# A change to a kernel

A Trainium2 kernel in raw Bass. Each change is traced through the code before it is run; then its result is given, and at the end why.

## The inputs

From the reference program:

~~~python
D_MODEL = 1024
BATCH = 1
SEQ = 512
DEPTH = 2
DEC_BATCH = 8
DEC_SEQ = 1
PAST_LEN = 2048
PAGE_SIZE = 128
N_A = DEPTH // 2
N_B = DEPTH - N_A
PLE_DIM = 256
EPS = 1e-6
GLA_HEADS = 4
GLA_DK = D_MODEL // 2
GLA_DV = D_MODEL
GLA_HK = GLA_DK // GLA_HEADS
GLA_HV = GLA_DV // GLA_HEADS
GATE_RANK = 16
GATE_NORM = 16.0
CHUNK = 64
GLA_IN = 2 * GLA_DK + 2 * GLA_DV + GATE_RANK
SB_HEADS = 16
SB_HD = D_MODEL // SB_HEADS
SB_WIDTH = SB_HEADS * SB_HD
Q_BLOCK = 128
SB_BIAS_INIT = -8.0
kernel_name = 'yoco_gla_stickbreaking_step'
_drawn_inputs = setup_inputs
def setup_inputs(seed: int = 0) -> dict:
    key = jax.random.key(seed)
    ks = jax.random.split(key, 24)
    n_pages = PAST_LEN // PAGE_SIZE
    n_pool = (DEC_BATCH * n_pages * 5) // 4
    def nrm(k, shape, scale=1.0):
        return jax.random.normal(k, shape, jnp.float32) * scale
    perm = jax.random.permutation(ks[5], n_pool)[:DEC_BATCH * n_pages]
    page_table = perm.reshape(DEC_BATCH, n_pages).astype(jnp.int32)
    return {
        'x_prompt': nrm(ks[0], (BATCH, SEQ, D_MODEL)),
        'x_sample': nrm(ks[1], (DEC_BATCH, DEC_SEQ, D_MODEL)),
        'state_gla': nrm(ks[2], (N_A, DEC_BATCH, GLA_HEADS, GLA_HK, GLA_HV), 0.3),
        'cache_k': nrm(ks[3], (n_pool, PAGE_SIZE, SB_HEADS, SB_HD)),
        'cache_v': nrm(ks[4], (n_pool, PAGE_SIZE, SB_HEADS, SB_HD)),
        'page_table': page_table,
        'p_prompt': nrm(ks[6], (DEPTH, BATCH, SEQ, PLE_DIM)),
        'p_sample': nrm(ks[7], (DEPTH, DEC_BATCH, DEC_SEQ, PLE_DIM)),
        'g_pre': 1.0 + nrm(ks[8], (DEPTH, D_MODEL), 0.05),
        'w_ple_gate': nrm(ks[9], (DEPTH, D_MODEL, D_MODEL), D_MODEL ** -0.5),
        'w_ple_up': nrm(ks[10], (DEPTH, PLE_DIM, D_MODEL), 0.5 * PLE_DIM ** -0.5),
        'g_ple': 1.0 + nrm(ks[11], (DEPTH, D_MODEL), 0.05),
        'gla_w_in': nrm(ks[12], (N_A, D_MODEL, GLA_IN), D_MODEL ** -0.5),
        'gla_w_gk2': nrm(ks[13], (N_A, GATE_RANK, GLA_DK), GATE_RANK ** -0.5),
        'gla_b_gk': nrm(ks[14], (N_A, GLA_DK), 0.1),
        'gla_g_out': 1.0 + nrm(ks[15], (N_A, GLA_HV), 0.05),
        'gla_w_out': nrm(ks[16], (N_A, GLA_DV, D_MODEL), 0.5 * GLA_DV ** -0.5),
        'g_kv': 1.0 + nrm(ks[17], (D_MODEL,), 0.05),
        'w_kv': nrm(ks[18], (D_MODEL, 2 * SB_WIDTH), D_MODEL ** -0.5),
        'sb_w_in': nrm(ks[19], (N_B, D_MODEL, 2 * SB_WIDTH), D_MODEL ** -0.5),
        'sb_bias': SB_BIAS_INIT + nrm(ks[22], (N_B, SB_HEADS), 0.3),
        'sb_w_out': nrm(ks[20], (N_B, SB_WIDTH, D_MODEL), 0.5 * SB_WIDTH ** -0.5),
        'g_final': 1.0 + nrm(ks[21], (D_MODEL,), 0.05),
    }
def setup_inputs(seed=0):
    import zlib
    import numpy as np
    out = dict(_drawn_inputs(seed))
    spreads = {}
    factors = {'cache_k': 8.0,
     'cache_v': 7.744,
     'g_ple': 8.0,
     'gla_g_out': 4.168,
     'sb_w_in': 8.0,
     'sb_bias': 8.0,
     'sb_w_out': 7.562}
    for name, (base, spread) in spreads.items():
        noise = np.random.default_rng([zlib.crc32(name.encode()), seed]).standard_normal(out[name].shape)
        drawn = base * np.exp(spread * noise) if base else spread * noise
        out[name] = __import__('jax').numpy.asarray(drawn.astype(out[name].dtype))
    for name, factor in factors.items():
        out[name] = (out[name] * factor).astype(out[name].dtype)
    return out
~~~

## The kernel

This version passes the check below. Parts that the changes do not touch are left out, as marked.

~~~python
import concourse.bass as bass
from concourse import mybir
from contextlib import ExitStack
F32 = mybir.dt.float32
F32R = mybir.dt.float32r
BF16 = mybir.dt.bfloat16
I32 = mybir.dt.int32
ALU = mybir.AluOpType
ACT = mybir.ActivationFunctionType
AX = mybir.AxisListType
P = 128
D = 1024
KT = D // P
NP_TOK = 512
NS = 8
T = NP_TOK + NS
H2 = T // 2
TB = NP_TOK // P
# ... lines 19 to 25 left out
SH, HD = 16, 64
NPG = 16
# ... lines 28 to 31 left out
SV = HV // P
# ... lines 33 to 47 left out
S_STAGES = (("qk", 8), ("v", 8), ("g", 8), ("wo", 8), ("up", 2), ("ple", 8), ("q1", 8))
# ... lines 49 to 51 left out
S_BANK = {"qk": 2, "v": 6, "g": 2, "wo": 5, "up": 6, "ple": 7, "q1": 5}
# ... lines 53 to 135 left out
        self.engine, self.sem, self.n = engine, sem, 0
# ... lines 137 to 144 left out
def build(nc, x_prompt, x_sample, state_gla, cache_k, cache_v, page_table, p_prompt, p_sample,
# ... lines 146 to 148 left out
    with ExitStack() as ctx:
# ... lines 150 to 162 left out
        hT = new("hT", [P, KT, T])
# ... lines 164 to 172 left out
        ident = new("ident", [P, P])
        ones = new("ones", [P, P])
# ... lines 175 to 192 left out
        ossq, ort, orstd = (new(n, [P, GH * TB]) for n in ("ossq", "ort", "orstd"))
# ... lines 194 to 203 left out
        hsA, hsB = new("hsA", [P, SV, P]), new("hsB", [P, SV, P])
# ... lines 205 to 221 left out
        gkT = new("gkT", [P, GH, NP_TOK])
# ... lines 223 to 238 left out
        xin = at("xin", [P, TB, D], F32, off_phase)
# ... lines 240 to 282 left out
        bank = [pp[i // 2][:, i % 2, :] for i in range(8)]
# ... lines 284 to 293 left out
        def S(name):
            if name not in sems:
                sems[name] = ctx.enter_context(nc.semaphore(name))
            return sems[name]
# ... lines 298 to 340 left out
        def _(sp):
# ... lines 342 to 364 left out
            def load_block(i):
                name, k = S_BLOCKS[i]
                w, c0 = {"qk": (gla_w_in[0], 0), "v": (gla_w_in[0], 1024), "g": (gla_w_in[0], 2048), "wo": (gla_w_out[0], 0),
# ... lines 368 to 381 left out
            def load_page(n):
# ... lines 383 to 385 left out
                if s == 8 and SLOT_TURN[NSB + n] == 1:
                    sp.wait_ge(S("sq_summed"), 3 * KT)
# ... lines 388 to 390 left out
            def query_everywhere(b):
# ... lines 392 to 395 left out
                sp.dma_start(qb[:, b % 2, :], q_rows[b:b + 1, :].to_broadcast([P, D])).then_inc(S(f"qb_in{b % 2}"), 16)
# ... lines 397 to 428 left out
        def _(pool):
            own = Steps(pool, S("pool_steps"))
            own.then(nc.gpsimd.memset(ident[:], 0.0))
            nc.gpsimd.affine_select(out=ident[:], in_=ident[:], compare_op=ALU.not_equal, fill=1.0, base=0,
                                    pattern=[[-1, P]], channel_multiplier=1).then_inc(S("ident"), 1)
# ... lines 434 to 436 left out
            nc.gpsimd.memset(ones[:], 1.0)
# ... lines 438 to 449 left out
            nc.gpsimd.tensor_copy(raw_pair(0)[:, :, 0:P].rearrange("p k (g t) -> p k g t", t=SW)[:, :, :, 0:RANK],
                                  wgk[:].unsqueeze(2).to_broadcast([P, KT, GH, RANK])).then_inc(S("gk_raw"), 1)
# ... lines 452 to 455 left out
            nc.gpsimd.tensor_copy(identb[:], ident[:])
# ... lines 457 to 462 left out
            def sum_squares(n):
                if n % KT == KT - 1:
                    return
                pool.wait_ge(S("sq"), n + 1)
# ... lines 467 to 474 left out
            def multiply_pages(job):
                for n in pages_at(job):
                    if on_pool(n):
# ... lines 478 to 480 left out
                        nc.gpsimd.tensor_tensor(slot[s][:], slot[s][:], qb[:, (n // NPG) % 2, :],
                                                ALU.mult).then_inc(S("k_mul_pool"), 1)
# ... lines 483 to 495 left out
        def _(act):
# ... lines 497 to 509 left out
            def split_hi(j):
# ... lines 511 to 522 left out
                nc.scalar.copy(hi, raw).then_inc(S("w_hi"), 1)
                if j % 2 == 0 and j and j != PHASES["K"][0]:
                    load_pair(p + 1)
            def x_hi(n, src):
                g = x_gain(n)
                dst = x_whole(n) if n // KT in xn else x_parts(n)[0]
                if g is None:
                    nc.scalar.copy(dst, src).then_inc(S("x_hi"), 1)
                else:
                    nc.scalar.activation(dst, src, ACT.Copy, scale=g).then_inc(S("x_hi"), 1)
            def square(n, src):
                if n >= 3 * KT + 2:
                    norm, tile = (n - 2) // KT - 3, (n - 2) % KT
                    if tile == KT - 1:
                        act.wait_ge(S("ss_mm"), norm + 1)
                    else:
                        act.wait_ge(S("sq_added"), (KT - 1) * norm + tile + 1)
                elif n >= 2:
                    act.wait_ge(S("sq_summed"), n - 1)
                nc.scalar.activation(work[:, n % 2, 0:tokens_of((0, 2, 3, 5, 6)[n // KT])], src, ACT.Square).then_inc(S("sq"), 1)
            def rms(i):
                if i < 3:
                    act.wait_ge(S("sq_summed"), KT * (i + 1))
                else:
                    act.wait_ge(S("ss_mm"), i - 2)
                t = NP_TOK if i < 2 else T
                if i < 2:
                    own.then(nc.scalar.activation(rstd[:, 0:t], bank[7], ACT.Ln, bias=epsc[:], scale=1.0 / D))
                else:
                    own.then(nc.scalar.activation(halves(rstd[:]), pp[3][:, :, 0:H2], ACT.Ln, bias=epsc[:], scale=1.0 / D))
                nc.scalar.activation(rstd[:, 0:t], rstd[:, 0:t], ACT.Exp, scale=-0.5).then_inc(S("r_root"), 1)
            def sigmoid_tile(n, src, dst):
                nc.scalar.activation(dst, src, ACT.Sigmoid).then_inc(S("sigm"), 1)
            def s_square(i, src):
                nc.scalar.activation(sgS[:], src, ACT.Square, accum_out=ssq[:, i:i + 1]).then_inc(S("s_sq"), 1)
            def s_root(i, src, n):
                nc.scalar.activation(srt[:, i:i + 1], src, ACT.Sqrt, bias=epsc[:], scale=1.0 / n).then_inc(S("s_sqrt"), 1)
            for e in range(2):
                act.dma_start(xin[:, :, e * 512:(e + 1) * 512], x_prompt[0].rearrange("(b p) d -> p b d", p=P)[:, :, e * 512:(e + 1) * 512]
                              ).then_inc(S(f"x_in{e}"), 16)
            act.dma_start(wgk[:, :, :], gla_w_in[0].rearrange("(k p) n -> p k n", p=P)[:, :, 3072:3072 + RANK]).then_inc(S("wgk_in"), 16)
            load_pair(1)
            act.wait_ge(S("consts"), 1)
            act.wait_ge(S("gcol_t"), 1)
            nc.scalar.copy(gcol[:], bank[7][:, 0:NVEC]).then_inc(S("gcol"), 1)
            act.wait_ge(S("xs_in"), 16 * 5)
            s_square(0, xs[:])
            act.wait_ge(S("bias_mm"), 1)
            s_root(0, sC[:, 320:321], D)
            nc.scalar.copy(biasbc[:], sC[:, 416:416 + SH])
            nc.scalar.activation(nbiasbc[:], sC[:, 416:416 + SH], ACT.Copy, scale=-1.0)
# ... lines 574 to 584 stand in the diff
            own.then(nc.scalar.activation(deS[:], dzS[:], ACT.Abs))
            own.then(nc.scalar.activation(deS[:], deS[:], ACT.Exp, scale=-1.0))
            nc.scalar.activation(deS[:], deS[:], ACT.Ln, bias=1.0).then_inc(S("s_ln"), 1)
            split_hi(3)
            act.wait_ge(S("s_dz"), 2)
            nc.scalar.activation(deS[:], dzS[:], ACT.Exp, scale=1 / GATE_NORM).then_inc(S("s_dec"), 1)
            def state_out(h):
                act.wait_ge(S("s_new"), (h + 1) * 2 * GH)
                act.dma_start(st_sample[0].rearrange("b h k v -> k (b h) v")[:, h * 2 * GH:(h + 1) * 2 * GH, :],
                              s0[:, h * 2 * GH:(h + 1) * 2 * GH, :]).then_inc(S("ss_out"), 16)
            act.wait_ge(S("gk_mm"), GH)
            for h in range(2):
                nc.scalar.activation(gkT[:, h, :], bank[4 + h], ACT.Identity, bias=gcol[:, BGK + h:BGK + h + 1]).then_inc(S("gk_half"), 1)
            split_hi(4)
            split_hi(5)
            state_out(0)
            split_hi(6)
            state_out(1)
            split_hi(7)
            state_out(2)
            def decays_size():
                act.wait_ge(S("gk_out"), GH // 2)
                act.wait_ge(S("ss_out"), 16 * GH)
                for h in range(GH):
                    own.did(nc.scalar.activation(gE[h], gkT[:, h, :], ACT.Abs))
                own.wait()
                for h in range(GH):
                    own.did(nc.scalar.activation(gE[h], gE[h], ACT.Exp, scale=-1.0))
            def decays_ln():
                own.wait()
                for h in range(GH):
                    nc.scalar.activation(gE[h], gE[h], ACT.Ln, bias=1.0).then_inc(S("gk_ln"), 1)
            def decays_exp(h):
                act.wait_ge(S("gk_d"), h + 1)
                nc.scalar.activation(dec[:, h, :], gkT[:, h, CH - 1:NP_TOK:CH], ACT.Exp, scale=1 / GATE_NORM)
                nc.scalar.activation(gE[h], gkT[:, h, :], ACT.Exp, scale=1 / GATE_NORM)
                own.did(nc.scalar.activation(gD[h], gD[h], ACT.Exp, scale=1 / GATE_NORM))
                own.wait()
                nc.scalar.activation(gkT[:, h, :], gkT[:, h, :], ACT.Exp, scale=-1 / GATE_NORM).then_inc(S("gk_e"), 1)
# ... lines 624 to 630 left out
            own.then(nc.scalar.activation(sgS[:], sB[:, HV:2 * HV], ACT.Square, accum_out=ssq[:, 1:2]))
# ... lines 632 to 641 left out
            nc.scalar.copy(upS[:], sA["up"]).then_inc(S("s_up"), 1)
# ... lines 643 to 651 left out
            def sum_page(job):
                for n in filter(on_act, pages_at(job - 1)):
                    act.wait_ge(S("k_mul_pool"), pool_pages(n + 1))
                    b = n // NPG
                    for h in range(SH):
                        part = slot[SLOT_OF[NSB + n]][:, h * HD:(h + 1) * HD]
                        ins = nc.scalar.activation(part, part, ACT.Copy,
                                                   accum_out=zall[:, n % NPG, b * SH + h:b * SH + h + 1])
                    ins.then_inc(S("k_act"), 1)
            def v_rows(u):
# ... lines 662 to 664 left out
                nc.scalar.copy(vtok[:, :, u * P:(u + 1) * P], bank[4].rearrange("p (b n) -> p b n", b=TB)).then_inc(S("v_out"), 1)
# ... lines 666 to 672 left out
            def o_copies(h):
                act.dma_start(st_prompt[0, 0, h], states[:, NCH - 1, :]).then_inc(S("st_out"), 16)
                act.wait_ge(S("o_mm"), h + 1)
                for b in range(TB):
                    own.did(nc.scalar.activation(work[:, b // 2, (b % 2) * HV:(b % 2 + 1) * HV], o_block(b), ACT.Square,
                                                 accum_out=ossq[:, TB * h + b:TB * h + b + 1]))
                nc.scalar.copy(qT[:, h, :], bank[6])
                nc.scalar.copy(kT[:, h, :], bank[7]).then_inc(S("o_out"), 1)
            def o_rms(h):
                own.wait()
                cols = slice(TB * h, TB * h + TB)
                own.then(nc.scalar.activation(ort[:, cols], ossq[:, cols], ACT.Ln, bias=epsc[:], scale=1.0 / HV))
# ... lines 685 to 689 left out
            for u in range(8):
# ... lines 691 to 697 left out
                if u == 7:
# ... lines 699 to 702 left out
                    for i in range(4):
                        x_hi(KT + i, gT[:, i, :])
# ... lines 705 to 708 left out
                if u % 2 == 0:
# ... lines 710 to 713 left out
                    nc.scalar.copy(kdtok[:, h % 2].rearrange("p b n -> p (b n)"), bank[4]).then_inc(S("kd_out"), 1)
# ... lines 715 to 717 left out
            for i in range(4, KT - 2):
                x_hi(KT + i, gT[:, i, :])
# ... lines 720 to 723 left out
            for i in range(KT - 2, KT):
                x_hi(KT + i, gT[:, i, :])
            def embedding(c, n, dst, src):
                act.wait_ge(S("pt"), n)
                nc.scalar.copy(dst[:, c, 0:NP_TOK], src).then_inc(S("p_out"), 1)
# ... lines 729 to 733 left out
            for u in range(8):
# ... lines 735 to 738 left out
                x_hi(2 * KT + u, hT[:, u, 0:NP_TOK])
                square(KT + u, hT[:, u, 0:NP_TOK])
# ... lines 741 to 745 left out
            for u in range(8):
# ... lines 747 to 752 left out
                x_hi(3 * KT + u, hT[:, u, :])
                square(2 * KT + u, hT[:, u, :])
# ... lines 755 to 760 left out
            def kv_tile(t):
# ... lines 762 to 768 left out
                nc.scalar.copy(dst, bank[4].rearrange("p (b n) -> p b n", b=TB))
                if t % 4 == 0 and t:
                    act.wait_ge(S("kv_ss"), 16 * (t // 4))
                nc.scalar.copy(sqacc[0:NS, (t % 4) * P:(t % 4 + 1) * P], bank[5][0:NS, 0:P]).then_inc(S("kv_out"), 1)
# ... lines 773 to 788 left out
            def sample_weights_out(g):
                act.wait_ge(S("a_t"), g + 1)
                nc.scalar.copy(zs[:, g * 16 * ZC:(g + 1) * 16 * ZC].rearrange("p (n k h) -> p n k h", k=3, h=SH)[:, :, 0:3:2],
# ... lines 792 to 804 left out
            def pair_queries(i):
# ... lines 806 to 809 left out
                nc.scalar.copy(qz[i % 4][0:HD, 0, :], q1T[0:HD, i, :])
                nc.scalar.copy(qz[i % 4][HD:P, 1, :], q1T[HD:P, i, :]).then_inc(S("qz"), 1)
            for i in range(24):
                j = PHASES["g1"][0] + i
                if i < 8:
# ... lines 815 to 822 left out
                    if i >= 4:
                        x_hi(4 * KT + 2 * i - 8, hT[:, 2 * i - 8, :])
                        x_hi(4 * KT + 2 * i - 7, hT[:, 2 * i - 7, :])
# ... lines 826 to 841 left out
            def head_weights(h):
# ... lines 843 to 845 left out
                nc.scalar.copy(pat[h % 2][:, 1024:1280], bank[1][:, 256:512])
                nc.scalar.copy(pat[h % 2][:, 512:1024], bank[4])
                nc.scalar.copy(pat[h % 2][:, 0:512], bank[3]).then_inc(S("at_act"), 1)
# ... lines 849 to 862 left out
            for i in range(KT):
                x_hi(5 * KT + i, g1T[:, i, :])
            for u in range(8):
# ... lines 866 to 868 left out
                if u == 0:
                    for c in range(2):
                        embedding(c, 3 + c, pT1, bank[4 + c])
                        nc.scalar.copy(pT1[:, c, NP_TOK:T], bank[6 + c][:, 0:NS]).then_inc(S("p_out"), 1)
                x_hi(6 * KT + u, hT[:, u, :])
                square(3 * KT + u, hT[:, u, :])
            for u in range(8):
# ... lines 876 to 883 left out
                if u:
                    k = u - 1
                    act.wait_ge(S("yt_t"), k + 1)
                    nc.scalar.copy(ystage[:, :, k * P:(k + 1) * P], bank[6].rearrange("p (b n) -> p b n", b=TB))
                    nc.scalar.copy(ysrow[:, k * P:(k + 1) * P], bank[7][0:NS, 0:P]).then_inc(S("y_out"), 1)
                act.wait_ge(S("h_new"), 8 + u + 1)
                square(4 * KT + u, hT[:, u, :])
# ... lines 891 to 902 left out
        def _(dve):
# ... lines 904 to 910 left out
            def x_lo(n, src):
                dve.wait_ge(S("x_hi"), n + 1)
                hi, lo = x_parts(n)
                g = x_gain(n)
                if g is None:
                    nc.vector.tensor_tensor(lo, src, hi.bitcast(F32), ALU.subtract).then_inc(S("x_ready"), 1)
                else:
                    nc.vector.scalar_tensor_tensor(lo, src, g, hi.bitcast(F32), ALU.mult,
                                                   ALU.subtract).then_inc(S("x_ready"), 1)
            def product_of(j):
                m = tiles_through(j) - 1
                dve.wait_ge(S("mm"), m + 1)
                if wide(j):
                    return pp[m % 2][:, :, 0:H2], halves
                return bank[banks_of(j)[0]], lambda ap: ap[:, 0:NP_TOK]
            def normed(j, dst):
                src, like = product_of(j)
                nc.vector.tensor_tensor(like(dst), src, like(rstd[:]), ALU.mult).then_inc(S("evac"), 1)
            def recip(i):
                dve.wait_ge(S("r_root"), i + 1)
            def s_recip(i):
                dve.wait_ge(S("s_sqrt"), i + 1)
                nc.vector.reciprocal(srstd[:, i:i + 1], srt[:, i:i + 1]).then_inc(S("s_rstd"), 1)
                dve.wait_ge(S("s_rstd"), i + 1)
            def s_stationary(dst, g0):
                gain = (gcol[:, g0:g0 + 2].unsqueeze(2).unsqueeze(3).to_broadcast([P, SV, GH, SW]) if g0 == GOUT else
                        gcol[:, g0:g0 + KT].rearrange("p (g v) -> p v g", v=SV).unsqueeze(3).to_broadcast([P, SV, GH, SW]))
                nc.vector.tensor_tensor(dst[:].rearrange("p v (g t) -> p v g t", g=GH), by_feature(sB[:, 0:HV]), gain,
                                        ALU.mult).then_inc(S("s_hs"), 1)
            nc.vector.memset(xs[:], 0.0).then_inc(S("s_zero"), 1)
            nc.vector.memset(psS[:], 0.0).then_inc(S("s_zero"), 1)
            dve.wait_ge(S("bias_in"), 16)
            nc.vector.tensor_copy(biasrow[0:1, SH:P].rearrange("o (b h) -> o b h", h=SH),
                                  biasrow[0:1, 0:SH].unsqueeze(1).to_broadcast([1, NS - 1, SH])).then_inc(S("bias_row"), 1)
            dve.wait_ge(S("gcol"), 1)
            dve.wait_ge(S("s_t"), 1)
            s_stationary(hsA, 0)
# ... lines 948 to 958 stand in the diff
            nc.vector.tensor_scalar(lrS[:], sB[0:SW, 336:336 + RANK], srstd[0:SW, 0:1], None, ALU.mult).then_inc(S("s_qk"), 1)
            dve.wait_ge(S("s_used"), S_DONE["qk"])
            rows = sA["qk"]
            nc.vector.tensor_scalar(qkS[:, 0:HK], rows[:, 0:HK], srstd[:, 0:1], HK ** -0.5, ALU.mult,
                                    ALU.mult).then_inc(S("s_qk"), 1)
            nc.vector.tensor_scalar(qkS[:, HK:2 * HK], rows[:, HK:2 * HK], srstd[:, 0:1], None, ALU.mult).then_inc(S("s_qk"), 1)
# ... lines 965 to 970 stand in the diff
            dve.wait_ge(S("s_t"), 2)
            nc.vector.tensor_copy(lrT[:], sB[0:RANK, 352:352 + SW]).then_inc(S("s_lrt"), 1)
            nc.vector.tensor_tensor(qmask[:], sB[:, 0:P].rearrange("p (h t) -> p h t", h=GH).unsqueeze(2).to_broadcast([P, GH, NS, SW]),
                                    mb[:].unsqueeze(1).to_broadcast([P, GH, NS, SW]), ALU.mult).then_inc(S("s_qmask"), 1)
            split_lo(2)
            dve.wait_ge(S("s_gk"), 1)
            nc.vector.tensor_tensor(dzS[:], sC[:, 384:384 + GH * NS].rearrange("p (h b) -> p h b", h=GH),
                                    gcol[:, BGK:BGK + GH].unsqueeze(2).to_broadcast([P, GH, NS]), ALU.add).then_inc(S("s_dz"), 1)
            dve.wait_ge(S("s_ln"), 1)
            nc.vector.scalar_tensor_tensor(dzS[:], dzS[:], 0.0, deS[:], ALU.min, ALU.subtract).then_inc(S("s_dz"), 1)
            dve.wait_ge(S("s_used"), S_DONE["v"])
            nc.vector.tensor_scalar(vS[:], sA["v"], srstd[:, 0:1], None, ALU.mult).then_inc(S("s_v"), 1)
            split_lo(3)
            def q_out(h):
                src, like = product_of(PHASES["q"][0] + h)
                nc.vector.scalar_tensor_tensor(qT[:, h, :], src, HK ** -0.5, like(rstd[:]), ALU.mult, ALU.mult).then_inc(S("evac"), 1)
            def sample_states(b):
                dve.wait_ge(S("s_outer"), (b // 2 + 1) * 2 * GH)
                for h in range(GH):
                    n = b * GH + h
                    nc.vector.scalar_tensor_tensor(s0[:, n, :], s0[:, n, :], deS[:, h, b:b + 1],
                                                   bank[4 + h][:, b % 2 * HV:(b % 2 + 1) * HV], ALU.mult, ALU.add).then_inc(S("s_new"), 1)
            q_out(0)
            dve.wait_ge(S("gk_mm"), GH)
            for h in range(2, GH):
                nc.vector.tensor_scalar(gkT[:, h, :], bank[4 + h], gcol[:, BGK + h:BGK + h + 1], None, ALU.add).then_inc(S("gk_out"), 1)
            split_lo(4)
            q_out(1)
            split_lo(5)
            dve.wait_ge(S("s_dec"), 1)
            dve.wait_ge(S("s0_in"), 16)
            sample_states(0)
            sample_states(1)
            q_out(2)
            split_lo(6)
            sample_states(2)
# ... lines 1007 to 1011 left out
            def decays_sum(h):
                g = gkT[:, h, :]
# ... lines 1014 to 1018 left out
                own.then(nc.vector.tensor_tensor_scan(g, chmask[:], g, 0.0, ALU.mult, ALU.add))
                chunks = g.rearrange("p (c n) -> p c n", n=CH)
                nc.vector.tensor_tensor(gD[h].rearrange("p (c n) -> p c n", n=CH),
                                        chunks[:, :, CH - 1:CH].to_broadcast([P, NCH, CH]), chunks,
                                        ALU.subtract).then_inc(S("gk_d"), 1)
            def decayed(h):
                dve.wait_ge(S("gk_e"), h + 1)
                nc.vector.tensor_tensor(qT[:, h, :], qT[:, h, :], gE[h], ALU.mult)
                nc.vector.tensor_tensor(gkT[:, h, :], gkT[:, h, :], kT[:, h, :], ALU.mult)
                nc.vector.tensor_tensor(kT[:, h, :], kT[:, h, :], gD[h], ALU.mult).then_inc(S("kdec"), 1)
            dve.wait_ge(S("s_sig"), 1)
            nc.vector.scalar_tensor_tensor(gS[:], sA["g"], srstd[:, 0:1], sgS[:], ALU.mult, ALU.mult).then_inc(S("s_gs"), 1)
# ... lines 1031 to 1034 left out
            nc.vector.scalar_tensor_tensor(ogS[:], sB[:, HV:2 * HV], srstd[:, 1:2], gS[:], ALU.mult, ALU.mult).then_inc(S("s_og"), 1)
# ... lines 1036 to 1043 left out
            s_stationary(hsA, 16)
# ... lines 1045 to 1051 left out
            own.then(nc.vector.tensor_tensor(sgS[:], sgS[:], upS[:], ALU.mult))
# ... lines 1053 to 1058 left out
            nc.vector.tensor_copy(hT[:, :, NP_TOK:T].rearrange("p (g v) t -> p v g t", v=SV),
                                  by_feature(sB[:, 0:HV])[:, :, :, 0:NS]).then_inc(S("s_h"), 1)
            s_recip(3)
            def score_pages(job, part=0, parts=1):
                pages = pages_at(job - 1)
                for n in pages[len(pages) * part // parts:len(pages) * (part + 1) // parts]:
# ... lines 1065 to 1069 left out
                    else:
                        dve.wait_ge(S(f"qb_in{b % 2}"), 16 * (b // 2 + 1))
                        dve.wait_ge(S(f"slot_in{SLOT_OF[NSB + n]}"), 16 * SLOT_TURN[NSB + n])
                        own.then(nc.vector.tensor_tensor(at, at, qb[:, b % 2, :], ALU.mult))
                    nc.vector.tensor_reduce(zall[:, n % NPG, b * SH:(b + 1) * SH], at.rearrange("p (h d) -> p h d", d=HD),
                                            AX.X, ALU.add).then_inc(S("k_used"), 1)
            for u in range(1, 8):
# ... lines 1077 to 1086 left out
                if u == 3:
                    dve.wait_ge(S("s_used"), S_DONE["q1"])
                    nc.vector.tensor_scalar(q1L[:], sA["q1"], srstd[:, 3:4], None, ALU.mult).then_inc(S("s_q1"), 1)
# ... lines 1090 to 1092 left out
            def state_steps(h, chunks):
# ... lines 1094 to 1096 left out
                for c in chunks:
# ... lines 1098 to 1102 left out
                    else:
                        dve.wait_ge(S("st_step"), h * NCH + c)
                        ins = nc.vector.scalar_tensor_tensor(states[:, c, :], states[:, c - 1, :],
                                                             dec[:, h, c:c + 1], kv, ALU.mult, ALU.add)
                    ins.then_inc(S("st_step"), 1)
            def gate_o(h):
                dve.wait_ge(S("o_t"), h + 1)
                for vt in range(2):
                    g = gT[:, 2 * h + vt, :]
                    last = nc.vector.tensor_tensor(g, bank[(4 if h < GH - 1 else 6) + vt], g, ALU.mult)
                last.then_inc(S("gated"), 1)
            def gate_normed(j):
                src, like = product_of(j)
                nc.vector.tensor_tensor(src, src, like(rstd[:]), ALU.mult).then_inc(S("g_n"), 1)
            def gate_silu(j, u):
                src = bank[banks_of(j)[0]]
                dve.wait_ge(S("sigm"), u + 1)
                nc.vector.tensor_tensor(gT[:, u, :], src, work[:, 2 + u % 2, 0:NP_TOK], ALU.mult).then_inc(S("evac"), 1)
            attm = attmask[:].bitcast(I32).unsqueeze(1).to_broadcast([P, TB, P])
# ... lines 1122 to 1150 left out
            def add_residual(j, u):
                src, like = product_of(j)
                nc.vector.tensor_tensor(like(hT[:, u, :]), src, like(hT[:, u, :]), ALU.add).then_inc(S("evac"), 1)
            def add_gated(j, u, n, done):
# ... lines 1155 to 1161 left out
                if wide(j):
                    own.then(nc.vector.tensor_tensor(halves(g), halves(g), pp[2][:, :, 0:H2], ALU.mult))
                    nc.vector.tensor_tensor(hT[:, u, 0:t], hT[:, u, 0:t], g, ALU.add).then_inc(S("h_new"), 1)
                else:
                    own.then(nc.vector.tensor_tensor(bank[4 + u % 2], bank[4 + u % 2], g, ALU.mult))
                    nc.vector.tensor_tensor(hT[:, u, 0:t], bank[4 + u % 2], hT[:, u, 0:t], ALU.add).then_inc(S("h_new"), 1)
# ... lines 1168 to 1187 left out
            def sample_rows(b):
                dve.wait_ge(S("v_used"), (b + 1) * PER_TWO)
                nc.vector.tensor_tensor(ob[:].rearrange("p (h d) -> p h d", d=HD),
                                        pp[3].rearrange("p t (h d) -> p (t h) d", d=HD),
                                        hmask[:].unsqueeze(2).to_broadcast([P, SH, HD]), ALU.mult).then_inc(S("ob"), 1)
            def sample_gate(b):
                dve.wait_ge(S("sf_mm"), b + 1)
                both = g1T[:, :, NP_TOK + 2 * b:NP_TOK + 2 * b + 2]
                nc.vector.tensor_tensor(both, both, bank[6].rearrange("p (k s n) -> p k s n", k=KT, s=2)[:, :, :, 0],
                                        ALU.mult).then_inc(S("so1_used"), 1)
            for i in range(24):
# ... lines 1199 to 1208 left out
                if i < 8:
# ... lines 1210 to 1212 left out
                    if i >= 4:
                        x_lo(4 * KT + 2 * i - 8, hT[:, 2 * i - 8, :])
                        x_lo(4 * KT + 2 * i - 7, hT[:, 2 * i - 7, :])
                    dve.wait_ge(S("sigm"), 16 + u + 1)
                    nc.vector.tensor_tensor(g1T[:, u, :], g1T[:, u, :], work[:, 2 + u % 2, :], ALU.mult).then_inc(S("silu"), 1)
# ... lines 1218 to 1225 left out
                if i == 8:
                    own.did(nc.vector.tensor_reduce(hmask[:], ident[:].rearrange("p (g h) -> p h g", h=SH), AX.X, ALU.add))
                    own.then(nc.vector.tensor_reduce(gmask[:], ident[:].rearrange("p (g h) -> p g h", h=SH), AX.X, ALU.add))
                    nc.vector.tensor_reduce(smask[:], gmask[:].rearrange("p (g s) -> p s g", s=2), AX.X,
                                            ALU.add).then_inc(S("masks_s"), 1)
                if i == 4:
                    nc.vector.memset(scum[:, PAST:PAST + 1], 1.0)
                    dve.wait_ge(S("s1_sig"), 4)
                    own.then(nc.vector.tensor_tensor_scan(scum[:, PAST - 1::-1], scum[:, PAST - 1::-1],
                                                          ones[:, 0:1].to_broadcast([P, PAST]), 1.0, ALU.mult, ALU.mult))
                    nc.vector.tensor_tensor(ssig[:], ssig[:], scum[:, 1:PAST + 1], ALU.mult).then_inc(S("a_s"), 1)
# ... lines 1237 to 1240 left out
            def head_scans(h):
                C = pcum[h % 2]
                for e, (_, _, blocks) in enumerate(ZBANKS):
                    dve.wait_ge(S("sig_p"), h * len(ZBANKS) + e + 1)
                    for q in blocks:
                        n, s = (q + 1) * P, SEG[q]
                        rev = C[:, s + n - 1:s - 1:-1] if s else C[:, n - 1::-1]
                        own.did(nc.vector.tensor_tensor_scan(rev, rev, ones[:, 0:1].to_broadcast([P, n]), 1.0,
                                                             ALU.mult, ALU.mult))
            def head_products(h):
                A, C = psig[h % 2], pcum[h % 2]
                own.wait()
                for q in range(TB):
                    n, s = (q + 1) * P, SEG[q]
                    a = A[:, PSEG[q]:PSEG[q] + n]
                    last = nc.vector.tensor_tensor(a, a, C[:, s + 1:s + n + 1], ALU.mult)
                last.then_inc(S("a_p"), 1)
            def gate_pair(i):
                dve.wait_ge(S("o_p"), i + 1)
                nc.vector.tensor_tensor(g1T[:, i, 0:NP_TOK], bank[5], g1T[:, i, 0:NP_TOK], ALU.mult).then_inc(S("u1_out"), 1)
# ... lines 1261 to 1279 left out
            for i in range(KT):
                x_lo(5 * KT + i, g1T[:, i, :])
            for u in range(8):
# ... lines 1283 to 1285 left out
                x_lo(6 * KT + u, hT[:, u, :])
            for u in range(8):
# ... lines 1288 to 1293 left out
                nc.vector.tensor_scalar(g1T[:, u, :], hT[:, u, :], gcol[:, GFINAL + u:GFINAL + u + 1], None,
                                        ALU.mult).then_inc(S("y_t"), 1)
# ... lines 1296 to 1304 left out
            for b in range(TB // 2):
                nc.vector.tensor_scalar(ystage[:, b, :], ystage[:, b, :], ytok[:, b:b + 1], None,
                                        ALU.mult).then_inc(S("y_done"), 1)
            nc.vector.tensor_scalar(ysrow[:, :], ysrow[:, :], ytok[0:NS, TB:TB + 1], None, ALU.mult).then_inc(S("y_done"), 1)
        @block.tensor
        def _(pe):
            pe.wait_ge(S("consts"), 1)
            pe.wait_ge(S("vec_in"), 96)
            nc.tensor.transpose(bank[7][:, 0:NVEC], vrows[:, :], ident[0:NVEC, 0:NVEC]).then_inc(S("gcol_t"), 1)
            def s_transposed(src):
                for v in range(SV):
                    last = nc.tensor.transpose(sB[:, v * P:(v + 1) * P], src[:, v * P:(v + 1) * P], ident[:])
# ... lines 1317 to 1321 left out
            def s_rows(name, hs, part=0, parts=1):
                n = dict(S_STAGES)[name]
                out = sA[name]
                for k in range(n * part // parts, n * (part + 1) // parts):
                    i = S_FIRST[name] + k
                    pe.wait_ge(S(f"slot_in{SLOT_OF[i]}"), 16 * SLOT_TURN[i])
                    w = slot[SLOT_OF[i]]
                    x = pTs[:, k, :] if name == "up" else hs[:, k % SV, SW * (k // SV):SW * (k // SV + 1)]
                    for g in range(GH):
                        if name == "qk":
                            cols = w[:].rearrange("p (s h n) -> p h s n", s=2, h=GH)[:, g]
                            dst = out[SW * g:SW * (g + 1), :].rearrange("p (s n) -> p s n", s=2)
                        else:
                            cols, dst = w[:, g * HV:(g + 1) * HV], out[SW * g:SW * (g + 1), :]
                        last = nc.tensor.matmul(dst, x, cols, start=(k == 0), stop=(k == n - 1), skip_group_check=True)
                    last.then_inc(S("s_used"), 1)
            def product(j, x0, wait_x=False, tiles=range(KT)):
# ... lines 1339 to 1345 left out
                if unsplit(j):
                    w = whole_view(j)
                    for k in tiles:
                        if wait_x:
                            pe.wait_ge(S("x_hi"), x0 + k + 1)
# ... lines 1351 to 1396 left out
            def add_squares(i, k):
                n = i * KT + k
                pe.wait_ge(S("sq"), n + 1)
                if i and k == 0:
                    pe.wait_ge(S("r_root"), i)
                sq, flags = work[:, n % 2, :], dict(start=(k == 0), stop=(k == KT - 1))
                if i < 2:
                    nc.tensor.matmul(bank[7], ones[:], sq[:, 0:NP_TOK], **flags).then_inc(S("sq_summed"), 1)
                    return
                for t in range(2):
                    last = nc.tensor.matmul(pp[3][:, t, 0:H2], ones[:], sq[:, t * H2:(t + 1) * H2], **flags)
                last.then_inc(S("sq_summed"), 1)
            def square_sum(i):
                n = (i + 1) * KT - 1
                pe.wait_ge(S("sq_added"), (KT - 1) * (i - 2))
                for t in range(2):
                    nc.tensor.matmul(pp[3][:, t, 0:H2], ones[:], sqacc[:, t * H2:(t + 1) * H2],
                                     start=True, stop=False)
                pe.wait_ge(S("sq"), n + 1)
                for t in range(2):
                    last = nc.tensor.matmul(pp[3][:, t, 0:H2], ones[:], work[:, n % 2, t * H2:(t + 1) * H2],
                                            start=False, stop=True)
                last.then_inc(S("ss_mm"), 1)
            def token_sums(sq, first):
                for b in range(TB):
                    nc.tensor.matmul(ysum[:, b:b + 1], sq[:, b * P:(b + 1) * P], ones[:, 0:1], start=(first and b == 0),
                                     stop=not first, skip_group_check=True)
                return nc.tensor.matmul(ysum[0:NS, TB:TB + 1], sq[:, NP_TOK:T], ones[:, 0:1], start=False,
                                        stop=not first, skip_group_check=True)
            def output_rows(k):
                pe.wait_ge(S("y_t"), k + 1)
                if k:
                    pe.wait_ge(S("y_out"), k)
                else:
                    pe.wait_ge(S("r_root"), 4)
                for b in range(TB):
                    nc.tensor.transpose(bank[6][:, b * P:(b + 1) * P], g1T[:, k, b * P:(b + 1) * P], ident[:])
                nc.tensor.transpose(bank[7][0:NS, 0:P], g1T[:, k, NP_TOK:T], ident[:]).then_inc(S("yt_t"), 1)
            def token_major(src, done, samples=True):
                for b in range(TB):
                    last = nc.tensor.transpose(bank[4][:, b * P:(b + 1) * P], src[:, b * P:(b + 1) * P], ident[:])
                if samples:
                    last = nc.tensor.transpose(bank[5][0:NS, 0:P], src[:, NP_TOK:T], ident[:])
                last.then_inc(done, 1)
            pe.wait_ge(S("xs_in"), 16 * 5)
            for c in range(2):
                nc.tensor.transpose(sB[:, HV + c * SW:HV + (c + 1) * SW], psS[:, c * P:(c + 1) * P], ident[0:SW, 0:SW])
            s_transposed(xs)
            s_sum(1)
            pe.wait_ge(S("bias_row"), 1)
            nc.tensor.matmul(sC[:, 416:416 + SH], ones[0:1, :], biasrow[0:1, 0:SH], start=True, stop=True)
            nc.tensor.matmul(sC[:, 432:433], biasrow[0:1, :], ones[0:1, 0:1], start=True, stop=True).then_inc(S("bias_mm"), 1)
            pe.wait_ge(S("x_in0"), 16)
            pe.wait_ge(S("gcol"), 1)
            for k in range(KT):
# ... lines 1452 to 1475 stand in the diff
            pe.wait_ge(S("s_lrt"), 1)
            pe.wait_ge(S("w2_in"), 16)
            for h in range(GH):
# ... lines 1479 to 1485 stand in the diff
            pe.wait_ge(S("s_v"), 1)
            pe.wait_ge(S("w2r_in"), 16 * GH)
            for h in range(GH):
                nc.tensor.matmul(bank[4 + h], w2r[SW * h:SW * h + RANK, :], sqacc[SW * h:SW * h + RANK, 0:NP_TOK],
                                 start=True, stop=True).then_inc(S("gk_mm"), 1)
            product(PHASES["q"][0] + 1, 0)
            def s_outer(b):
                if b == 0:
                    pe.wait_ge(S("s_kmask"), 1)
                    pe.wait_ge(S("s_v"), 1)
                    pe.wait_ge(S("gk_out"), GH // 2)
                    pe.wait_ge(S("gk_half"), GH // 2)
                if b >= 2:
                    pe.wait_ge(S("s_new"), b // 2 * 2 * GH)
                for h in range(GH):
                    nc.tensor.matmul(bank[4 + h][:, b % 2 * HV:(b % 2 + 1) * HV], kmask[SW * h:SW * (h + 1), b, :],
                                     vS[SW * h:SW * (h + 1), :], start=True, stop=True).then_inc(S("s_outer"), 1)
            def s_attend(b):
                if b == 0:
                    pe.wait_ge(S("s_qmask"), 1)
                pe.wait_ge(S("s_new"), (b + 1) * GH)
                for h in range(GH):
                    last = nc.tensor.matmul(sB[SW * h:SW * (h + 1), HV:2 * HV], qmask[:, h, b, :], s0[:, b * GH + h, :],
                                            start=(b == 0), stop=(b == NS - 1), skip_group_check=True)
                if b == NS - 1:
                    last.then_inc(S("s_o"), 1)
            s_outer(0)
            s_outer(1)
            for h in range(2, GH):
                product(PHASES["q"][0] + h, 0)
                for b in (2 * h - 4, 2 * h - 3):
                    s_attend(b)
                    s_outer(b + 2)
            pe.wait_ge(S("s_dz"), 1)
            s_rows("g", hsA)
            product(PHASES["k"][0], 0)
# ... lines 1522 to 1530 left out
            pe.wait_ge(S("s_hs"), 2)
            s_rows("wo", hsB)
# ... lines 1533 to 1536 left out
            s_rows("up", None)
            product(PHASES["v"][0], 0)
            pe.wait_ge(S("s_hs"), 3)
            s_rows("ple", hsA)
# ... lines 1541 to 1545 left out
            for u in range(1, 8):
# ... lines 1547 to 1555 left out
                if u in (2, 3):
                    pe.wait_ge(S("s_hs"), 4)
                    s_rows("q1", hsB, u - 2, 2)
            def gla_scores(h):
# ... lines 1560 to 1567 left out
                for b in range(TB):
                    last = nc.tensor.transpose(bank[4][:, b * P:(b + 1) * P], kT[:, h, b * P:(b + 1) * P], ident[:])
# ... lines 1570 to 1573 left out
            def gla_inside(h):
                for b in range(TB):
                    last = nc.tensor.matmul(bank[5][:, b * P:(b + 1) * P], gkT[:, h, b * P:(b + 1) * P],
# ... lines 1577 to 1597 left out
            def gla_turned(h):
# ... lines 1599 to 1601 left out
                for vt in range(2):
                    for b in range(TB):
                        last = nc.tensor.transpose(bank[(4 if h < GH - 1 else 6) + vt][:, b * P:(b + 1) * P],
                                                   o_rows(h, b)[:, vt * P:(vt + 1) * P], ident[:])
# ... lines 1606 to 1619 left out
            def embedded(pin, c, bk):
                for b in range(TB):
                    last = nc.tensor.transpose(bank[bk][:, b * P:(b + 1) * P], pin[:, b, c * P:(c + 1) * P], ident[:])
# ... lines 1623 to 1640 left out
            for u in range(3, 8):
                product(wo + u, KT)
                add_squares(1, u - 3)
            add_squares(1, KT - 3)
            up_tile0(0)
            up_tile0(1)
            add_squares(1, KT - 2)
            for u in range(8):
                if u == 0:
                    product(PHASES["ple0"][0], 2 * KT, wait_x=True, tiles=range(KT - 2))
                    add_squares(1, KT - 1)
# ... lines 1652 to 1654 left out
                if u >= 2:
                    up_tile0(u)
                    add_squares(2, u - 2)
            for u in range(8):
                if u == 0:
                    product(PHASES["q1"][0], 3 * KT, wait_x=True, tiles=range(KT - 2))
                    add_squares(2, KT - 2)
                    add_squares(2, KT - 1)
# ... lines 1663 to 1670 left out
            def sample_scores_back(g):
# ... lines 1672 to 1675 left out
                for c in range(4):
                    last = nc.tensor.transpose(bank[SBANKS[g]][:, c * P:(c + 1) * P], zall[:, g * 4 + c, :], ident[:])
                last.then_inc(S("z_t"), 1)
            def sample_weights_back(g):
                if g == 0:
                    pe.wait_ge(S("a_s"), 1)
                for c in range(4):
                    j = g * 4 + c
                    last = nc.tensor.transpose(bank[SBANKS[g]][:, c * P:(c + 1) * P], ssig[:, j * P:(j + 1) * P], ident[:])
# ... lines 1685 to 1705 left out
            def weights_back(h):
# ... lines 1707 to 1709 left out
                for kb in (0, 1, 3, 2):
# ... lines 1711 to 1713 left out
                    for q in range(kb, TB):
                        last = nc.tensor.transpose(bank[bk][:, c0 + (q - kb) * P:c0 + (q - kb + 1) * P],
                                                   psig[h % 2][:, PSEG[q] + kb * P:PSEG[q] + (kb + 1) * P], ident[:])
# ... lines 1717 to 1744 left out
            def sample_features(b):
                pe.wait_ge(S("ob"), b + 1)
                pe.wait_ge(S("masks_s"), 1)
                for i in range(KT):
                    last = nc.tensor.matmul(bank[6][:, i * HD:(i + 1) * HD], ob[:, i * P:(i + 1) * P],
                                            smask[:].unsqueeze(2).to_broadcast([P, 2, HD // 2]),
# ... lines 1751 to 1789 left out
            for c in range(2):
                embedded(pin1, c, 4 + c)
                nc.tensor.transpose(bank[6 + c][:, 0:NS], ps1[:, c * P:(c + 1) * P],
                                    ident[0:NS, 0:NS]).then_inc(S("pt"), 1)
# ... lines 1794 to 1806 left out
            pe.wait_ge(S("sq"), 5 * KT)
# ... lines 1808 to 1831 left out
~~~

## The check

Each version is built for the chip and then run in the instruction-level simulator with its race detector on. The run must end, and the outputs must be finite and agree with the reference within bounds. A version can fail by a data race, a semaphore race, a deadlock, NaN or inf, wrong values, a read of memory that it has not written, or a refusal by the build. The simulator fills memory that was never written with NaN and refuses most reads of bytes that still belong to an earlier tile. The race detector takes semaphore waits and drains, with what follows from them, as order. Queue order serves between TensorE's matmuls and transposes, except in the row-tile case below; on another engine it does not order a compute instruction's write after an earlier compute instruction's read, whatever the distance. It also counts as data races, when nothing orders them, two engines on one PSUM bank and 32-partition quadrant, reads included; two matmuls from different row tiles of one tiling mode into one bank and quadrant; and two Pool instructions in which different Q7 cores both read or both write the same 16 partitions, the cores being counted from each operand's start partition. A wait on an engine's compute instruction covers its earlier compute instructions. Most reads of SBUF or PSUM bytes last written under another tensor's name are refused, padding included.

## Change 1, to the kernel above

~~~diff
--- before.py
+++ after.py
@@ -574,11 +574,17 @@
             nc.scalar.copy(biascol[:], sC[:, 432:433])
             nc.scalar.activation(nbiascol[:], sC[:, 432:433], ACT.Copy, scale=-1.0).then_inc(S("bias_out"), 1)
             for k in range(KT):
-                act.wait_ge(S("x_T"), k + 1)
-                x_hi(k, hT[:, k, 0:NP_TOK])
-                square(k, hT[:, k, 0:NP_TOK])
+                act.wait_ge(S("xt"), k + 1)
+                x_hi(k, bank[4 + k % 3])
+                if k % 2:
+                    nc.scalar.copy(hT[:, k, 0:NP_TOK], bank[4 + k % 3]).then_inc(S("x_T_act"), 1)
             split_hi(0)
             split_hi(1)
+            act.wait_ge(S("x_in0"), 16)
+            act.wait_ge(S("x_in1"), 16)
+            for b in range(TB):
+                nc.scalar.activation(gkT[:, 0:2, :].rearrange("p h t -> p (h t)"), xin[:, b, :], ACT.Square,
+                                     accum_out=ossq[:, b:b + 1]).then_inc(S("sq"), KT // TB)
             rms(0)
             split_hi(2)
             act.wait_ge(S("s_dz"), 1)
@@ -948,11 +954,13 @@
             nc.vector.tensor_copy(pTs[:], sB[:, HV:HV + 2 * SW].rearrange("p (c t) -> p c t", c=2)).then_inc(S("s_p"), 1)
             s_recip(0)
             for k in range(KT):
-                dve.wait_ge(S("xt"), k + 1)
-                nc.vector.tensor_copy(hT[:, k, 0:NP_TOK], bank[4 + k % 3]).then_inc(S("x_T"), 1)
-                if k:
-                    x_lo(k - 1, hT[:, k - 1, 0:NP_TOK])
-            x_lo(KT - 1, hT[:, KT - 1, 0:NP_TOK])
+                if k % 2 == 0:
+                    dve.wait_ge(S("xt"), k + 1)
+                    nc.vector.tensor_copy(hT[:, k, 0:NP_TOK], bank[4 + k % 3]).then_inc(S("x_T"), 1)
+                    dve.wait_ge(S("x_T"), k // 2 + 1)
+                else:
+                    dve.wait_ge(S("x_T_act"), k // 2 + 1)
+                x_lo(k, hT[:, k, 0:NP_TOK])
             split_lo(0)
             split_lo(1)
             dve.wait_ge(S("s_lr"), 1)
@@ -965,6 +973,9 @@
             dve.wait_ge(S("s_qk"), 3)
             nc.vector.tensor_tensor(kmask, qkS[:, HK:2 * HK].unsqueeze(1).to_broadcast([P, NS, HK]),
                                     m8[:].unsqueeze(2).to_broadcast([P, NS, HK]), ALU.mult).then_inc(S("s_kmask"), 1)
+            dve.wait_ge(S("sq"), KT)
+            nc.vector.tensor_tensor(gkT[:, 2, :].rearrange("p (b t) -> p b t", b=TB), ident[:].unsqueeze(1).to_broadcast([P, TB, P]),
+                                    ossq[:, 0:TB].unsqueeze(2).to_broadcast([P, TB, P]), ALU.mult).then_inc(S("sq_diag"), 1)
             recip(0)
             src, _ = product_of(0)
             nc.vector.tensor_tensor(sqacc[:, 0:NP_TOK], src, rstd[:, 0:NP_TOK], ALU.mult).then_inc(S("evac"), 1)
@@ -1452,24 +1463,29 @@
                 if k == KT // 2:
                     pe.wait_ge(S("x_in1"), 16)
                 if k >= 3:
-                    pe.wait_ge(S("x_T"), k - 2)
+                    pe.wait_ge(S("x_hi"), k - 2)
+                    pe.wait_ge(S("x_T"), (k - 3) // 2 + 1)
+                    if (k - 2) // 2:
+                        pe.wait_ge(S("x_T_act"), (k - 2) // 2)
                 for b in range(TB):
                     last = nc.tensor.transpose(bank[4 + k % 3][:, b * P:(b + 1) * P], xin[:, b, k * P:(k + 1) * P], ident[:])
                 last.then_inc(S("xt"), 1)
-                if k >= 2:
-                    add_squares(0, k - 2)
-            add_squares(0, KT - 2)
-            add_squares(0, KT - 1)
-            pe.wait_ge(S("s_hs"), 1)
+                if k >= 3:
+                    if k == 3:
+                        pe.wait_ge(S("bias_out"), 1)
+                        pe.wait_ge(S("s_hs"), 1)
+                    s_rows("qk", hsA, k - 3, KT)
             pe.wait_ge(S("s_p"), 1)
             pe.wait_ge(S("wgk_in"), 16)
             for k in range(KT):
                 last = nc.tensor.matmul(sB[0:SW, 336:336 + RANK], hsA[:, k % SV, SW * (k // SV):SW * (k // SV + 1)], wgk[:, k, :],
                                         start=(k == 0), stop=(k == KT - 1))
             last.then_inc(S("s_lr"), 1)
-            pe.wait_ge(S("bias_out"), 1)
-            s_rows("qk", hsA)
+            for k in range(5, KT):
+                s_rows("qk", hsA, k, KT)
             product(0, 0, wait_x=True)
+            pe.wait_ge(S("sq_diag"), 1)
+            nc.tensor.matmul(bank[7], ones[:], gkT[:, 2, :], start=True, stop=True).then_inc(S("sq_summed"), KT)
             pe.wait_ge(S("s_qk"), 3)
             nc.tensor.transpose(sB[:, 0:P], qkS[:, 0:P], ident[:])
             nc.tensor.transpose(sB[0:RANK, 352:352 + SW], lrS[:], ident[0:SW, 0:SW]).then_inc(S("s_t"), 1)
@@ -1479,7 +1495,8 @@
                 last = nc.tensor.matmul(sC[:, 384 + h * NS:384 + (h + 1) * NS], w2[:, h * P:(h + 1) * P], lrT[:, 0:NS],
                                         start=True, stop=True)
             last.then_inc(S("s_gk"), 1)
-            pe.wait_ge(S("x_T"), KT)
+            pe.wait_ge(S("x_T"), KT // 2)
+            pe.wait_ge(S("x_T_act"), KT // 2)
             s_rows("v", hsA)
             product(PHASES["q"][0], 0)
             pe.wait_ge(S("evac"), 1)
~~~

### Trace

1. The hunks, in order.
- ACT, line 574: the k loop waits on `xt` instead of `x_T`; `x_hi` reads PSUM `bank[4 + k % 3]` instead of `hT`; odd k also copies that bank into `hT[:, k, 0:512]` and raises the new `x_T_act`; `square(k, ...)` goes. Four Square activations on `xin[:, b, :]` write `gkT[:, 0:2, :]` and `ossq[:, b]`, each adding 2 to `sq`.
- DVE, line 948: only even k copies the bank into `hT` (`x_T`, now 4 in all); odd k waits on `x_T_act`; `x_lo(k)` follows in the same trip.
- DVE, line 965: a new product `ident` × `ossq[:, 0:4]` into `gkT[:, 2, :]`, after `sq >= 8`, raising `sq_diag`.
- PE, line 1452: new waits for k >= 3; `add_squares(0, ·)` goes; `s_rows("qk", ...)` is split into 8 parts, five inside the loop; one matmul into `bank[7]` adds 8 to `sq_summed`.
- PE, line 1479: `x_T >= 8` becomes `x_T >= 4` and `x_T_act >= 4`.

2. The readers of the transposed bank, trip by trip. PE writes `bank[4 + k % 3]` on all 128 partitions with four transposes and ends with `last.then_inc(S("xt"), 1)`.
- k = 0, bank 4. ACT: `act.wait_ge(S("xt"), 1)`, then `x_hi(0, bank[4])`. DVE: `dve.wait_ge(S("xt"), 1)`, then `tensor_copy(hT[:, 0, 0:NP_TOK], bank[4])`.
- k = 1, bank 5. ACT reads twice, in `x_hi` and in the copy. DVE does not read PSUM: it waits for `x_T_act >= 1` and `x_lo(1)` reads `hT`.
- k = 2, bank 6. ACT and DVE both read, each after `xt >= 3`.
- k = 4, bank 5, and k = 6, bank 4: both read again.
- k = 7, bank 5: ACT alone.

3. Is the ACT read ordered against the DVE read on an even trip? For k = 0, the DVE waits before the copy are `bias_in`, `gcol`, `s_t`, `s_sqrt` and `s_rstd` (inside `s_recip(0)`), and `xt >= 1`. `gcol` and `s_sqrt` come from ACT instructions issued before the k loop, so they cover nothing of `x_hi(0)`. The wait `dve.wait_ge(S("x_hi"), n + 1)` sits in `x_lo`, which comes after the copy and after `dve.wait_ge(S("x_T"), k // 2 + 1)`. That orders `x_lo` after `x_hi(0)`, but not the copy.

4. The reverse order, DVE copy before ACT read. `x_hi` is printed whole and holds no wait. ACT's earlier waits are `consts`, `gcol_t`, `xs_in`, `bias_mm` and `xt >= 1`. The increment that makes `xt` 1 follows PE waits `bias_row`, `x_in0` and `gcol`; `bias_row` is a DVE instruction earlier than the copy, and PE waits on `x_T` only from k = 3. No chain leads from the copy of k = 0 to `x_hi(0)`. The old wait `act.wait_ge(S("x_T"), k + 1)` went together with the old `hT` source. Both engines read the whole of bank 4, all four quadrants, released by the same increment. The Trainium skill, "PSUM — Partial Sum Buffer", states that two engines on one bank and quadrant collide even when both only read, and the check counts reads as well. This pair is an unordered PSUM access.

5. The later even trips. At k = 2 DVE has waited for `x_hi >= 2` in `x_lo(1)`, which covers `x_hi(1)` and not `x_hi(2)`. ACT's `xt >= 3` carries no DVE order. At k = 4, `xt >= 5` follows PE's `x_T >= (4 - 3) // 2 + 1 = 1`, the copy of k = 0 only; the copy of k = 4 is number 3. At k = 6 PE waits for `x_T >= 2`, and the copy is number 4. The same unordered pair therefore stands at k = 2, 4 and 6.

6. PE's reuse of the banks. k = 3 overwrites bank 4 of tile 0 after `x_hi >= 1` and `x_T >= 1`; `(3 - 2) // 2 = 0` skips the third wait, and tile 0 has no ACT copy. k = 4 overwrites tile 1 after `x_hi >= 2` and `x_T_act >= 1`. k = 5 overwrites tile 2 after `x_hi >= 3` and `x_T >= 2`. k = 6 overwrites tile 3 after `x_hi >= 4` and `x_T_act >= 2`. k = 7 overwrites tile 4 after `x_hi >= 5` and `x_T >= 3`. Every earlier reader is covered on each of the five trips.

7. `x_lo(k)` reads `hT[:, k]`: on even k after its own queue's `x_T >= k // 2 + 1`, on odd k after `x_T_act >= k // 2 + 1`, which gives 1, 2, 3, 4 for k = 1, 3, 5, 7. Those counts match the four ACT copies.

8. Semaphore totals. `sq` gets 4 × (8 // 4) = 8, as eight squares gave before, and DVE waits for exactly 8. `sq_summed` gets 8 in one step, and `rms(0)` waits for `KT * 1 = 8`. `square(8)` waits for `sq_summed >= 7` and `square(9)` for 8; the jump from 0 to 8 comes from one instruction, so a single increment meets both. `x_T` and `x_T_act` each end at 4, as the last hunk expects.

9. A cycle through `rms(0)`? ACT squares, then waits for `sq_summed >= 8`. PE raises it after `product(0, ...)` and `sq_diag`. DVE raises `sq_diag` after `s_lr`, `s_used` for "qk" and `sq >= 8`, and before `recip(0)`. PE issues `s_lr` and all eight "qk" parts before `product(0, ...)`, and ACT issues `split_hi(0)` and `split_hi(1)` before the squares. The printed lines form no cycle. Most waits of `product` and `split_hi` are left out.

10. The new sum. `ossq[p, b]` is the sum of squares of token 128b + p over 1024 features; the output view `gkT[:, 0:2, :]` holds 2 × 512 = 1024 columns, matching `xin[:, b, :]`. The diagonal product puts `ossq[p, b]` at column 128b + p, and `ones.T @ gkT[:, 2, :]` spreads it over all partitions of `bank[7]`, 512 columns, with `start=True`. The arithmetic equals the old sum. The four squares write the same `gkT` bytes one after another with no wait between them; that is a possible second finding, later than step 4. The earlier reader of `bank[7]`, the `gcol` copy, is covered by `pe.wait_ge(S("gcol"), 1)`.

11. The moved "qk" rows. They write `S_BANK["qk"] = 2` after `bias_out >= 1` and `s_hs >= 1` at k = 3, both of which precede the k loops of ACT and DVE. The banks of `sB` and `sC` are left out, so the interleaving with the `s_lr` group cannot be traced.

12. Weighing. The unordered ACT and DVE reads of bank 4 at k = 0 follow from printed lines, hold on every schedule, and come at the first changed instructions, ahead of the repeated `gkT` writes and of any effect on values. The forecast is a data race, a PSUM bank conflict between `x_hi(0, bank[4])` and the DVE copy.

Verdict before the run: it fails with a data race (chance of passing: 4 in 100).

### Result

The version failed with a data race.

~~~text
PsumBankConflict: PSUM bank conflict (core 0): Activation READ(pp2) and the earlier DVE READ(pp2) both use PSUM bank 4, partitions 0-31, and nothing orders them: the earlier instruction is DVE instruction #7 and engine Activation is only synchronized with DVE instructions through #3.
Prior Instruction I-6235 : DVE TensorCopy wait:S[xt]>=1 out=[dt.float32@hT_49_set:[[4160, 128], [1, 512]]] in=[dt.float32@pp2_set:[[1024, 128], [1, 512]]]  update:S[x_T]++1
Current Instruction I-4588 : ACT Activation wait:S[xt]>=1 out=[dt.float32r@xa_hi_91_set:[[4160, 128], [1, 512]]] in=[dt.float32@pp2_set:[[1024, 128], [1, 512]], 0, dt.float32@gcol_62_set:[[54, 128], [1, 1]], 0] func=ActivationFunctionType.Copy  update:S[x_hi]++1
~~~

## Trying a fix

Steps 3 and 4 found this fault: the message's bank 4 is tile 0, read by ACT's x_hi and the DVE copy after only xt >= 1. An x_T wait on even trips must order them. Step 10's unwaited gkT squares likely need order too.

~~~diff
--- before.py
+++ after.py
@@ -576,4 +576,6 @@
             for k in range(KT):
                 act.wait_ge(S("xt"), k + 1)
+                if k % 2 == 0:
+                    act.wait_ge(S("x_T"), k // 2 + 1)
                 x_hi(k, bank[4 + k % 3])
                 if k % 2:
@@ -584,4 +586,6 @@
             act.wait_ge(S("x_in1"), 16)
             for b in range(TB):
+                if b:
+                    act.wait_ge(S("sq"), b * (KT // TB))
                 nc.scalar.activation(gkT[:, 0:2, :].rearrange("p h t -> p (h t)"), xin[:, b, :], ACT.Square,
                                      accum_out=ossq[:, b:b + 1]).then_inc(S("sq"), KT // TB)
~~~

On k = 0, 2, 4 and 6 the waits ask for x_T counts 1 to 4, raised by the matching copies. DVE reaches each copy needing only earlier x_hi tiles, so no cycle forms. The square waits ask for 2, 4 and 6, already owed by ACT's preceding squares. The main risk is a hidden one: left-out tensors may reuse the bytes of xin, which ACT now reads later than PE's transposes. Chance of passing: 66 in 100.

The patched version passed the check.

The run confirms that `x_T` orders the paired reads, in the simulator; the patched version was not run on a chip. The patch cures the fault: on even trips ACT reads the bank only after the DVE copy has completed. "needing only earlier x_hi tiles" is false: the copies also need `xt`, and from k = 2 `x_T_act`. The square waits went untested alone, so their need is unproven.

## Why change 1 failed

Two engines that access one PSUM bank and quadrant at the same time collide, reads included; the rule comes from the Trainium skill, "PSUM — Partial Sum Buffer". In the passing kernel the DVE copy was the only read of the transposed tile in PSUM: ACT waited on `x_T` and read `hT` in SBUF. That page reports the collision error and wrong read data on trn2, so on a chip both would be likely wherever the two reads overlap (not run).

The trace in hindsight. Steps 3 and 4 decided it. The repeat at k = 2, 4 and 6 in step 5 was never reported, since the check stopped at k = 0; the patched version orders those trips as well. The words "carries no DVE order" in step 5 are too wide: `xt` follows the DVE instruction behind `bias_row`, as step 4 says, but it covers no copy of that trip. The repeated `gkT` writes of step 10 are not settled: the patched version waits between them. Steps 9 and 11 rested on left-out lines of `product`, `split_hi` and the banks of `sB` and `sC`. The patched version keeps the PE order and the DVE lines examined there, so those doubts close in the simulator only.

To carry over. When a change points an engine's access, a read or a write, at a PSUM bank and 32-partition quadrant that another engine also accesses, check that semaphore waits or drains order the two accesses themselves; for two readers, a shared wait on the TensorE producer does not order them.
